# A change to a kernel

A Trainium2 kernel in Tile. Each change is traced through the code before it is run; then its result is given, and at the end why.

## The inputs

From the reference program:

~~~python
D_MODEL = 1024
BATCH = 1
SEQ = 512
DEPTH = 1
CHUNK = 64
N_MEM = 256
EPS = 1e-6
NEG_INF = -1e30
N_NORMS = 6
BRANCH_DIM = D_MODEL // 2
N_BRANCH = 3
HEAD_DIM = 64
A_Q_HEADS = BRANCH_DIM // HEAD_DIM
A_KV_HEADS = 2
A_GROUP = A_Q_HEADS // A_KV_HEADS
A_Q_DIM = A_Q_HEADS * HEAD_DIM
A_KV_DIM = A_KV_HEADS * HEAD_DIM
WINDOW = 128
WINDOW_CHUNKS = WINDOW // CHUNK
ATT_BLOCK = 128
SGU_CHUNK = 128
SGU_GROUPS = 4
SGU_DIM = BRANCH_DIM
SGU_GROUP_DIM = SGU_DIM // SGU_GROUPS
POOL_WINDOWS = (2, 4, 8, 16)
POOL_GROUPS = 4
POOL_DIM = BRANCH_DIM
POOL_GROUP_DIM = POOL_DIM // POOL_GROUPS
IN_SIZES = (A_Q_DIM, A_KV_DIM, A_KV_DIM, SGU_DIM, SGU_DIM, POOL_DIM, N_BRANCH * D_MODEL)
IN_DIM = A_Q_DIM + 2 * A_KV_DIM + 2 * SGU_DIM + POOL_DIM + N_BRANCH * D_MODEL
MEM_HEADS = 4
MEM_HEAD_DIM = 128
MEM_DIM = MEM_HEADS * MEM_HEAD_DIM
D_FF = 4 * D_MODEL
MLA_HEADS = 8
MLA_Q_RANK = 384
MLA_KV_RANK = 256
MLA_NOPE_DIM = 64
MLA_ROPE_DIM = 32
MLA_V_DIM = 64
FOX_HEADS = 8
def setup_inputs(seed=0):
    out = dict(first_inputs(seed))
    for name, value in second_inputs(seed + 1).items():
        if name != "x":
            out[name + "_2"] = value
    return out
def setup_inputs(seed=0):
    import zlib
    import numpy as np
    out = dict(_drawn_inputs(seed))
    spreads = {}
    factors = {'attn_sinks': 8.0,
     'b_ada_2': 8.0,
     'norm1_g_2': 8.0,
     'mla_qa_g_2': 8.0,
     'mla_kva_g_2': 8.0,
     'w_uq_2': 4.902,
     'mla_q_g_2': 8.0,
     'mla_k_g_2': 8.0,
     'fox_q_g_2': 8.0,
     'fox_k_g_2': 8.0,
     'b_f_2': 4.184,
     'norm2_g_2': 8.0}
    for name, (base, spread) in spreads.items():
        noise = np.random.default_rng([zlib.crc32(name.encode()), seed]).standard_normal(out[name].shape)
        drawn = base * np.exp(spread * noise) if base else spread * noise
        out[name] = __import__('jax').numpy.asarray(drawn.astype(out[name].dtype))
    for name, factor in factors.items():
        out[name] = (out[name] * factor).astype(out[name].dtype)
    return out
~~~

## The kernel

This version passes the check below. Parts that the changes do not touch are left out, as marked.

~~~python
import math
from contextlib import ExitStack
import numpy as np
import concourse.bass as bass
import concourse.tile as tile
from concourse import mybir
from concourse._compat import with_exitstack
import concourse._compat as _compat
def _warn_once_fixed(msg, *args, **kwargs):
    kwargs.pop("level", None)
    pass
_compat.warn_once_per_call_stack = _warn_once_fixed
_compat.log.warn_once_per_call_stack = _warn_once_fixed
try:
    import concourse.bass as _b
    _b.log.warn_once_per_call_stack = _warn_once_fixed
except Exception:
    pass
FT = mybir.dt.float32
FR = mybir.dt.float32r
BF = mybir.dt.bfloat16
F16 = mybir.dt.float16
I32 = mybir.dt.int32
U32 = mybir.dt.uint32
AF = mybir.ActivationFunctionType
OP = mybir.AluOpType
AX = mybir.AxisListType
PSUM = bass.MemoryType.PSUM
DRAM = bass.MemoryType.DRAM
S = 512
D = 1024
KT = 8
EPS = 1e-6
NEG = -1e30
P_LAYOUT = [
# ... lines 36 to 44 left out
P_N = _n
C_LAYOUT = [
# ... lines 47 to 54 left out
C_N = _n
# ... lines 56 to 58 left out
    def put(name, a):
        a = np.asarray(a, f)
        c[:, C_COL[name]:C_COL[name] + a.shape[1]] = a
# ... lines 62 to 82 left out
def pack_fm(w, tiles):
    k = w.shape[0] // 128
    cols = np.concatenate(tiles)
    a = w[:, cols].reshape(k, 128, len(tiles), 128)
    return np.ascontiguousarray(a.transpose(2, 1, 0, 3))
def rng_tiles(lo, hi):
    return [np.arange(i, i + 128) for i in range(lo, hi, 128)]
def col(v):
    return np.asarray(v).reshape(-1, 128).T
# ... lines 92 to 98 left out
    tiles = [np.concatenate([np.arange(j * 64, j * 64 + 64), np.arange((4 + j) * 64, (4 + j) * 64 + 64)]) for j in range(4)]
# ... lines 100 to 146 left out
    def put(name, b):
        b = np.asarray(b)
        b = b.reshape(128, -1)
        p[:, P_COL[name]:P_COL[name] + b.shape[1]] = b
# ... lines 151 to 179 left out
def tile_kernel(ctx, tc, I, out):
    nc = tc.nc
    V, A, G, T = nc.vector, nc.scalar, nc.gpsimd, nc.tensor
    per = ctx.enter_context(tc.tile_pool(name="per", bufs=1))
    dram = ctx.enter_context(tc.tile_pool(name="dram", bufs=1, space=DRAM))
# ... lines 185 to 187 left out
    def open_psum(**bufs):
        st = ExitStack()
        pl.psum = st.enter_context(tc.tile_pool(name="psum", bufs=1, space=PSUM, reuse_waits="tile"))
        pl.banks = bufs
        return st
    def ps(name, tag, shape=(128, 512)):
        return pl.psum.tile(list(shape), FT, name=name, tag=tag, bufs=pl.banks[tag])
    x = per.tile([128, KT, S], FT, name="x")
    prm = per.tile([128, P_N], FT, name="prm")
    cst = per.tile([128, C_N], FT, name="cst")
    nc.sync.dma_start(x[:, 0], I["xT"][:, 0])
    nc.sync.dma_start(prm, I["params"])
    def P(name, j=0, n=1):
        return prm[:, P_COL[name] + j:P_COL[name] + j + n]
    def C(name, j=0, n=1):
        return cst[:, C_COL[name] + j:C_COL[name] + j + n]
    ident = C("ident", 0, 128)
    one = C("one")
    def g(name, dt=FT, shape=(128, 512)):
        return pl.g.tile(list(shape), dt, name=name, tag="g")
    def small(name, n, dt=FT):
        if n <= 8:
            return pl.sm.tile([128, n], dt, name=name, tag="s", bufs=40)
        return pl.sm.tile([128, n], dt, name=name, tag="sb", bufs=6)
    def split(h, l, src, scale=None, eng=None):
        if scale is None:
            A.activation(h, src, AF.Copy)
            (eng or V).tensor_tensor(l, src, h.bitcast(FT), op=OP.subtract)
        else:
            A.activation(h, src, AF.Copy, scale=scale)
            V.scalar_tensor_tensor(l, src, scale, h.bitcast(FT), op0=OP.mult, op1=OP.subtract)
    fillers = []
    count = [0]
    def fetch(ap, n=1024, eng=None):
        r = pl.w.tile([128, 1024], FT, name="wr", tag="wr", bufs=pl.nr)
        nc.sync.dma_start(r[:, :n], ap)
        h = pl.w.tile([128, 1024], FR, name="wh", tag="wh", bufs=pl.nh)
        l = pl.w.tile([128, 1024], FR, name="wl", tag="wl", bufs=pl.nh)
        split(h[:, :n], l[:, :n], r[:, :n], eng=eng)
        count[0] += 1
        if fillers and count[0] % 3 == 0:
            fillers.pop(0)()
        return h[:, :n], l[:, :n]
    def mm3(o, pairs):
        n = len(pairs)
        for j, ((wh, wl), (xh, xl)) in enumerate(pairs):
            T.matmul(o, wh, xh, start=j == 0, stop=False)
            T.matmul(o, wh, xl, start=False, stop=False)
            T.matmul(o, wl, xh, start=False, stop=j == n - 1)
    def linear(w, X, tag="mm"):
        h, l = w if isinstance(w, tuple) else fetch(w, len(X) * 128)
        h = h.rearrange("p (k c) -> p k c", c=128)
        l = l.rearrange("p (k c) -> p k c", c=128)
        o = ps("acc", tag)
        mm3(o, [((h[:, j], l[:, j]), X[j]) for j in range(len(X))])
        return o
    def linear2(w, X):
        k = len(X)
        h, l = w if isinstance(w, tuple) else fetch(w, 2 * k * 128)
        h = h.rearrange("p (m k c) -> p m k c", m=2, k=k)
        l = l.rearrange("p (m k c) -> p m k c", m=2, k=k)
        for a in range(2):
            o = ps("acc", "mm")
            mm3(o, [((h[:, a, j], l[:, a, j]), X[j]) for j in range(k)])
            yield o
    def ss_cols(o, sq, rhs):
        for t in range(sq.shape[-1] // 128):
            T.matmul(o[:, t], sq[:, t * 128:(t + 1) * 128], rhs, start=True, stop=True)
    def rsqrt_mean(dst, src, n, inv):
        v = small("vv", n)
        V.tensor_scalar(v, src, inv, EPS, op0=OP.mult, op1=OP.add)
        G.tensor_tensor(dst, v, mhalf[:, :n], op=OP.pow)
    def bcast(r, name, tag="tp", nt=4):
        o = ps(name, tag)
        for t in range(nt):
            T.transpose(o[:, t * 128:(t + 1) * 128], r[:, t:t + 1].to_broadcast([128, 128]), ident)
        return o
    def token_rstd(sq, dim, nt=4, name="rs"):
        o = ps(name + "_p", "tp")
        ov = o[:, :nt].rearrange("p (t c) -> p t c", c=1)
        ss_cols(ov, sq, one)
        r = small(name, nt)
        rsqrt_mean(r, o[:, :nt], nt, 1.0 / dim)
        return r
    class SumSq:
        def __init__(self, width=512, tag="sq"):
            self.acc, self.width, self.tag = None, width, tag
        def add(self, src):
            if self.width == 256:
                q = pl.bd.tile([128, 256], FT, name="sq", tag=self.tag, bufs=3)
            else:
                q = g("sq")
            A.activation(q, src, AF.Square)
            if self.acc is None:
                self.acc = q
            else:
                G.tensor_tensor(self.acc, self.acc, q, op=OP.add)
    st1 = ExitStack()
    pl.sm = st1.enter_context(tc.tile_pool(name="small", bufs=1))
    pl.w = st1.enter_context(tc.tile_pool(name="weights", bufs=1))
    pl.nr, pl.nh = 3, 4
    stg1 = ExitStack()
    pl.bd = stg1.enter_context(tc.tile_pool(name="boundary", bufs=1))
    pl.g = stg1.enter_context(tc.tile_pool(name="generic", bufs=32))
    sta = ExitStack()
    adp = sta.enter_context(tc.tile_pool(name="ada", bufs=1))
    st_ps = open_psum(mm=4, sc=2, tp=2)
    ada = {}
    def ada_unit(c, k):
        def run():
            r = pl.w.tile([128, 1024], FT, name="wr", tag="wr", bufs=pl.nr)
            nc.sync.dma_start(r, I["w_ada"][k * 128:(k + 1) * 128, c * 1024:(c + 1) * 1024])
            if k == 0:
                ada[c] = adp.tile([128, 1024], FT, name="adaacc", tag="adaacc", bufs=1)
                V.tensor_scalar(ada[c], r, silc[:, 0:1], None, op0=OP.mult)
            else:
                V.scalar_tensor_tensor(ada[c], r, silc[:, k:k + 1], ada[c], op0=OP.mult, op1=OP.add)
            if k == KT - 1:
                o = ps("ada_p", "tp")
                for j in range(8):
                    T.matmul(o[:, j:j + 1], ada[c][:, j * 128:(j + 1) * 128], one, start=True, stop=True)
                V.tensor_tensor(mod[:, c * 8:(c + 1) * 8], o[:, :8], P("b_ada", c * 8, 8), op=OP.add)
        return run
    ALL = slice(0, 512)
    HALVES = (slice(0, 256), slice(256, 512))
    class Gained:
        def __init__(self, j0):
            self.j0, self.X, self.R, self.ss = j0, [], None, {}
        def take(self, k, c=ALL):
            if len(self.X) == k:
                self.X.append((g("xh", FR), g("xl", FR)))
            h, l = self.X[k]
            split(h[:, c], l[:, c], x[:, k, c], P("g_norm", self.j0 + k))
            if k == 0:
                self.ss[c.start] = SumSq(c.stop - c.start, "sq2")
            self.ss[c.start].add(x[:, k, c])
        def finish(self, c=ALL):
            n = (c.stop - c.start) // 128
            r = token_rstd(self.ss[c.start].acc, D, nt=n, name="nr")
            rp = bcast(r, "nrb", nt=n)
            if self.R is None:
                self.R = g("R")
            V.tensor_copy(self.R[:, c], rp[:, :n * 128])
            return self.R
    class Collect:
        def __init__(self, j0, c=ALL):
            self.j0, self.c, self.n = j0, c, c.stop - c.start
            self.ys, self.ss = [], SumSq(self.n)
        def take(self, o, keep):
            if keep is not o:
                A.activation(keep, o, AF.Copy)
            self.ss.add(o)
            self.ys.append(keep)
        def finish(self, then):
            r = token_rstd(self.ss.acc, D, nt=self.n // 128, name="pr")
            rp = bcast(r, "prb", nt=self.n // 128)[:, :self.n]
            for k in range(KT):
                t = g("pt_")[:, :self.n]
                V.scalar_tensor_tensor(t, self.ys[k], P("g_norm", self.j0 + k), rp, op0=OP.mult, op1=OP.mult)
                (G if k in (2, 5) else V).tensor_tensor(x[:, k, self.c], x[:, k, self.c], t, op=OP.add)
                then(k, self.c)
    def part(X, c):
        return [(h[:, c], l[:, c]) for h, l in X]
    def linears_halved(ws_, X):
        os_ = [ps("acc", "mm") for _ in ws_]
        for c in HALVES:
            for (h, l), o in zip(ws_, os_):
                h_ = h.rearrange("p (k c) -> p k c", c=128)
                l_ = l.rearrange("p (k c) -> p k c", c=128)
                mm3(o[:, c], [((h_[:, j], l_[:, j]), p) for j, p in enumerate(part(X, c))])
        return os_
    w_first = [fetch(I["w_in"][m]) for m in (10,)]
    for k in range(1, KT):
        nc.sync.dma_start(x[:, k], I["xT"][:, k])
        if k == 2:
            w_first.append(fetch(I["w_in"][11]))
    nc.sync.dma_start(cst, I["consts"])
    w_first += [fetch(I["w_in"][m]) for m in (12, 13)]
    n0 = Gained(0)
    for k in range(KT):
        n0.take(k)
    X = n0.X
    identb = per.tile([128, 128], BF, name="identb")
    V.tensor_copy(identb, ident)
    maskw = per.tile([128, 256], BF, name="maskw")
# ... lines 373 to 375 left out
    maskc = per.tile([128, 128], BF, name="maskc")
    io = per.tile([128, 128], FT, name="io")
    G.iota(io, pattern=[[1, 128]], base=0, channel_multiplier=-1, allow_small_or_imprecise_dtypes=True)
    V.tensor_scalar(maskc, io, 0.0, NEG, op0=OP.is_gt, op1=OP.mult)
    mhalf = per.tile([128, 64], FT, name="mhalf")
    G.memset(mhalf, -0.5)
    mod = per.tile([128, 48], FT, name="mod")
    silc = per.tile([128, 8], FT, name="silc")
    first_p = [linear(w, X) for w in w_first]
    R = n0.finish()
    st2 = ExitStack()
    br = st2.enter_context(tc.tile_pool(name="branches", bufs=1))
    def proj_in(m):
        return linear(I["w_in"][m], X)
    def branch_tiles():
        h = br.tile([128, 4, 512], FR, name="bh", tag="bh", bufs=2)
        l = br.tile([128, 4, 512], FR, name="bl", tag="bl", bufs=2)
        return h, l
    branch = {}
    ws = g("ws").rearrange("p (g i) -> p g i", g=4)
    nc.sync.dma_start(ws, I["w_s"])
    G.memset(ws[64:128, :, 0:64], 0.0)
    bs = g("bs").rearrange("p (g i) -> p g i", g=4)
    nc.sync.dma_start(bs, bass.AP(tensor=I["b_s"].tensor, offset=I["b_s"].offset, ap=[[0, 128], [128, 4], [1, 128]]))
    gs = g("gs")
    nc.sync.dma_start(gs, bass.AP(tensor=I["g_sgu"].tensor, offset=I["g_sgu"].offset, ap=[[0, 128], [1, 512]]))
    def gelu_in(o):
        z = g("suz")
        V.tensor_tensor(z, o, R, op=OP.mult)
        A.activation(z, z, AF.Gelu_apprx_tanh)
        return z
    sv = [gelu_in(o) for o in first_p]
    u = [gelu_in(proj_in(m)) for m in range(6, 10)]
    vn = []
    for t in range(4):
# ... lines 411 to 413 left out
        z = g("vn")
        ss = small("ss", 1)
        A.activation(z, o, AF.Square, accum_out=ss)
        r = small("rsv", 1)
        rsqrt_mean(r, ss, 1, 1.0 / 512)
        V.scalar_tensor_tensor(z, o, r, gs, op0=OP.mult, op1=OP.mult)
        vn.append(z)
    yh, yl = branch[1] = branch_tiles()
    for c in range(4):
        o = ps("sp", "sc")
        for n in range(4):
            T.matmul(o[:, n * 128:(n + 1) * 128], vn[n][:, c * 128:(c + 1) * 128], ws[:, c], start=True, stop=True)
        z = g("spz")
        V.tensor_tensor(z.rearrange("p (n i) -> p n i", n=4), o.rearrange("p (n i) -> p n i", n=4),
                        bs[:, c:c + 1].to_broadcast([128, 4, 128]), op=OP.add)
        V.tensor_tensor(z, z, u[c], op=OP.mult)
        split(yh[:, c], yl[:, c], z)
    A.activation(silc, P("c", 0, 8), AF.Tanh, scale=0.5)
    V.scalar_tensor_tensor(silc, silc, 1.0, P("c", 0, 8), op0=OP.add, op1=OP.mult)
    V.tensor_scalar(silc, silc, 0.5, None, op0=OP.mult)
    for c in range(6):
        for k in range(KT):
            fillers.append(ada_unit(c, k))
    wp = g("wp").rearrange("p (g d) -> p g d", g=4)
    nc.sync.dma_start(wp, I["w_pool"])
    yh, yl = branch[2] = branch_tiles()
    for gi, w in enumerate((2, 4, 8, 16)):
        o = proj_in(14 + gi)
        c = br.tile([128, 528], FT, name="pc", tag="pc", bufs=2)
        G.memset(c[:, :16], 0.0)
        V.tensor_tensor(c[:, 16:], o, R, op=OP.mult)
        a = c
        step, lo = 1, 0
        while step < w:
            lo += step
            b = br.tile([128, 528], FT, name="pb", tag="pb", bufs=2)
            V.tensor_tensor(b[:, lo:], a[:, lo:], a[:, lo - step:528 - step], op=OP.add)
            a = b
            step *= 2
        d = g("pd")
        V.scalar_tensor_tensor(d, a[:, 16:], 1.0 / w, c[:, 16:], op0=OP.mult, op1=OP.subtract)
        f = small("pf", 16)
        V.tensor_tensor(f, a[:, 16:32], C("poolinv", gi * 16, 16), op=OP.mult)
        V.tensor_tensor(d[:, :16], f, c[:, 16:32], op=OP.subtract)
        o = ps("po", "sc")
        T.matmul(o, wp[:, gi], d, start=True, stop=True)
        split(yh[:, gi], yl[:, gi], o, P("pool_scale", gi))
    q = []
    for m in range(5):
        o = proj_in(m)
        d = g("qk")
        V.tensor_tensor(d, o, R, op=OP.mult)
        q.append(d)
    kk = q.pop()
    o = proj_in(5)
    vf = g("vf")
    V.tensor_tensor(vf, o, R, op=OP.mult)
    vt_p = ps("vt_p", "tp")
    for t in range(4):
        T.transpose(vt_p[:, t * 128:(t + 1) * 128], vf[:, t * 128:(t + 1) * 128], ident)
    vt = g("vt")
    A.activation(vt, vt_p, AF.Copy)
    NG = 8
    gate_of = {}
    order = [(n, m) for n in (1, 2, 0) for m in range(KT)]
    merged = []
    def gate(j):
        if j >= len(order):
            return
        n, m = order[j]
        o = proj_in(18 + n * 8 + m)
        t = br.tile([128, 512], FT, name="gate", tag="gate", bufs=NG)
        V.tensor_tensor(t, o, R, op=OP.mult)
        A.activation(t, t, AF.Tanh, scale=0.5)
        gate_of[n, m] = t
    def project(i, n, mps=range(4)):
        bh, bl = branch[n]
        for mp in mps:
            for a, o in enumerate(linear2(I["w_branch"][n * 4 + mp], [(bh[:, k], bl[:, k]) for k in range(4)])):
                m = 2 * mp + a
                gt = gate_of[n, m]
                if i == 0:
                    y = g("merged")
                    V.scalar_tensor_tensor(y, gt, 1.0, o, op0=OP.add, op1=OP.mult)
                    merged.append(y)
                else:
                    V.scalar_tensor_tensor(gt, gt, 1.0, o, op0=OP.add, op1=OP.mult)
                    G.tensor_tensor(merged[m], merged[m], gt, op=OP.add)
                gate(i * 8 + m + NG)
    for j in range(NG):
        gate(j)
    project(0, 1)
    yh, yl = branch[0] = branch_tiles()
    soft = {}
    def win_scores(n, kv):
        c0 = 128 if n == 0 else 0
        rows = slice(kv * 64, kv * 64 + 64)
        out_ = []
        for pr in range(2):
            s = ps("s", "sc").rearrange("p (a k) -> p a k", a=2)
            for a in range(2):
                j = 2 * pr + a
                T.matmul(s[:, a, c0:], q[j][rows, n * 128:(n + 1) * 128],
                         kk[rows, (n - 1) * 128 + c0:(n + 1) * 128], start=True, stop=False)
                T.matmul(s[:, a, c0:], identb, maskw[:, c0:], start=False, stop=True)
            sk = P("sinks", 4 * kv + 2 * pr, 2)
            mx = small("mx", 2)
            V.reduce_max(mx, s[:, :, c0:], axis=AX.X)
            nm = small("nm", 2)
            V.scalar_tensor_tensor(nm, mx, 0.125, sk, op0=OP.mult, op1=OP.max)
            V.tensor_scalar(nm, nm, -1.0, None, op0=OP.mult)
            se = small("se", 2)
            V.tensor_tensor(se, sk, nm, op=OP.add)
            A.activation(se, se, AF.Exp)
            p = g("p").rearrange("p (a k) -> p a k", a=2)
            sm = small("sm", 2)
            for a in range(2):
                A.activation(p[:, a, c0:], s[:, a, c0:], AF.Exp, bias=nm[:, a:a + 1], scale=0.125,
                             accum_out=sm[:, a:a + 1])
            V.tensor_tensor(sm, sm, se, op=OP.add)
            V.reciprocal(sm, sm)
            for a in range(2):
                V.tensor_scalar(p[:, a, c0:], p[:, a, c0:], sm[:, a:a + 1], None, op0=OP.mult)
            out_.append(p)
        soft[n, kv] = out_
    def win_values(n):
        kbs = [1] if n == 0 else [0, 1]
        pts = {}
        for kv in range(2):
            for kb in kbs:
                pp = ps("pt_p", "tp")
                for j in range(4):
                    T.transpose(pp[:, j * 128:(j + 1) * 128], soft[n, kv][j // 2][:, j % 2, kb * 128:(kb + 1) * 128], ident)
                pts[kv, kb] = g("pt")
                if kb == 0:
                    V.tensor_copy(pts[kv, kb], pp)
                else:
                    A.activation(pts[kv, kb], pp, AF.Copy)
        o = ps("o", "tp")
        for kb in kbs:
            b = n - 1 + kb
            for kv in range(2):
                T.matmul(o[kv * 64:kv * 64 + 64], vt[:, b * 128 + kv * 64:b * 128 + kv * 64 + 64], pts[kv, kb],
                         start=kb == kbs[0], stop=kb == kbs[-1], skip_group_check=True)
        split(yh[:, :, n * 128:(n + 1) * 128], yl[:, :, n * 128:(n + 1) * 128], o.rearrange("p (j c) -> p j c", j=4))
    for n in range(4):
        win_scores(n, 0)
        win_scores(n, 1)
        project(1, 2, (n,))
        if n:
            win_values(n - 1)
    win_values(3)
    project(2, 0)
    M = []
    for m in range(KT):
        h, l = g("mh", FR), g("ml", FR)
        split(h, l, merged[m], 0.5)
        M.append((h, l))
    y1 = Collect(8)
    for m in range(KT):
        y1.take(linear(I["w_out"][m], M), g("y"))
    st2.close()
    st2 = ExitStack()
    mp_ = st2.enter_context(tc.tile_pool(name="mem", bufs=1, reuse_waits="tile"))
    mem = mp_.tile([128, KT, 256], FT, name="mem")
    nc.sync.dma_start(mem, I["memT"])
    MX = []
    mh = mp_.tile([128, KT, 256], FR, name="mh_")
    ml = mp_.tile([128, KT, 256], FR, name="ml_")
    mss = SumSq(256)
    for k in range(KT):
        split(mh[:, k], ml[:, k], mem[:, k], P("g_mem", k))
        MX.append((mh[:, k], ml[:, k]))
        mss.add(mem[:, k])
    rm = token_rstd(mss.acc, D, nt=2, name="nmr")
    rm_p = bcast(rm, "nmb", nt=2)
    Rm = mp_.tile([128, 256], FT, name="Rm")
    V.tensor_copy(Rm, rm_p[:, :256])
    mk = mp_.tile([128, 4, 256], FT, name="mk")
    mv = mp_.tile([128, 2, 512], FT, name="mv")
    n2 = Gained(16)
    y1.finish(n2.take)
    X = n2.X
    for m in range(4):
# ... lines 598 to 600 left out
        o = ps("acc", "mm")
        mm3(o[:, :256], [((h[:, j], l[:, j]), MX[j]) for j in range(KT)])
        V.tensor_tensor(mk[:, m], o[:, :256], Rm, op=OP.mult)
    ov = [ps("acc", "mm"), ps("acc", "mm")]
    for kp in range(4):
# ... lines 606 to 608 left out
        for t in range(2):
            tk = slice(t * 128, (t + 1) * 128)
            for a in range(2):
                k = 2 * kp + a
                T.matmul(ov[t], mh[:, k, tk], h[:, a], start=k == 0, stop=False)
                T.matmul(ov[t], ml[:, k, tk], h[:, a], start=False, stop=False)
                T.matmul(ov[t], mh[:, k, tk], l[:, a], start=False, stop=k == KT - 1)
    for t in range(2):
        A.activation(mv[:, t], ov[t], AF.Copy, scale=rm[:, t:t + 1])
    R = n2.finish()
    sc_m = 1.0 / math.sqrt(128)
    OM = []
    qms, pms = {}, {}
    def mem_query(hd):
        o = linear(I["w_q_mem"][hd], X)
        qms[hd] = g("qm")
        V.tensor_tensor(qms[hd], o, R, op=OP.mult)
    def mem_scores(hd):
        p = pms[hd] = mp_.tile([128, 4, 256], FT, name="pm", tag="pm", bufs=2)
        for tp in range(2):
            sm = small("smm", 2)
            nm = small("nmm", 2)
            s = ps("sm_", "sc").rearrange("p (a k) -> p a k", a=2)
            for a in range(2):
                t = 2 * tp + a
                T.matmul(s[:, a], qms[hd][:, t * 128:(t + 1) * 128], mk[:, hd], start=True, stop=True)
            V.reduce_max(nm, s, axis=AX.X)
            V.tensor_scalar(nm, nm, -sc_m, None, op0=OP.mult)
            for a in range(2):
                t = 2 * tp + a
                A.activation(p[:, t], s[:, a], AF.Exp, bias=nm[:, a:a + 1], scale=sc_m, accum_out=sm[:, a:a + 1])
            V.reciprocal(sm, sm)
            for a in range(2):
                t = 2 * tp + a
                V.tensor_scalar(p[:, t], p[:, t], sm[:, a:a + 1], None, op0=OP.mult)
    def mem_values(hd):
        p = pms[hd]
        pts = []
        for kb in range(2):
# ... lines 648 to 653 left out
            else:
                A.activation(pt, pp, AF.Copy)
            pts.append(pt)
        o = ps("om", "tp")
        for kb in range(2):
            T.matmul(o, mv[:, kb, hd * 128:(hd + 1) * 128], pts[kb], start=kb == 0, stop=kb == 1)
        h, l = g("omh", FR), g("oml", FR)
        split(h, l, o)
        OM.append((h, l))
    mem_query(0)
    mem_query(1)
# ... lines 665 to 670 left out
    mem_values(3)
    ys = [g("y") for _ in range(KT)]
    n4 = Gained(32)
    for c in HALVES:
        y3 = Collect(24, c)
        m = 0
        for mp in range(4):
            h, l = fetch(I["w_o_mem"][mp])
            h = h.rearrange("p (m k c) -> p m k c", m=2, k=4)
            l = l.rearrange("p (m k c) -> p m k c", m=2, k=4)
            for a in range(2):
                o = ps("acc", "mm")
                mm3(o[:, c], [((h[:, a, j], l[:, a, j]), p) for j, p in enumerate(part(OM, c))])
                y3.take(o[:, c], ys[m][:, c])
                m += 1
# ... lines 686 to 688 left out
        R = n4.finish(c)
    X = n4.X
# ... lines 691 to 693 left out
    tab = st3.enter_context(tc.tile_pool(name="tables", bufs=1, reuse_waits="tile", side="right"))
    st2 = ExitStack()
    ff = st2.enter_context(tc.tile_pool(name="ffn", bufs=1, reuse_waits="tile"))
    yacc = ff.tile([128, KT, 512], FT, name="yacc")
    MAGIC = 12582912.0
    tabs = {}
    def trig(posf, invf):
        ang = g("ang")
        V.tensor_scalar(ang, posf, invf, None, op0=OP.mult)
        kq = g("kq")
        V.tensor_scalar(kq, ang, 1.0 / (2.0 * math.pi), MAGIC, op0=OP.mult, op1=OP.add)
        V.tensor_scalar(kq, kq, MAGIC, None, op0=OP.subtract)
        c1 = 6.28125
        c2 = float(np.float32(round((2.0 * math.pi - c1) * 2 ** 20) / 2 ** 20))
# ... lines 708 to 712 left out
        A.activation(sn, ang, AF.Sin)
        A.activation(cs, ang, AF.Sin, scale=0.5)
        A.activation(cs, cs, AF.Square)
        V.tensor_scalar(cs, cs, -2.0, 1.0, op0=OP.mult, op1=OP.add)
        return sn, cs
    def table(sn, cs, a, b, sgn, more, name):
        bc = small("bc", 1)
        V.tensor_tensor(bc, b, sgn, op=OP.mult)
        ac = a
        if more is not None:
            ac = small("ac", 1)
            V.tensor_tensor(ac, a, more, op=OP.mult)
        t = tab.tile([128, 512], FT, name=name, tag=name)
        V.tensor_scalar(t, cs, ac, None, op0=OP.mult)
        V.scalar_tensor_tensor(t, sn, bc, t, op0=OP.mult, op1=OP.add)
        tabs[name] = t
    def rotary_tables():
        posi = g("posi", I32)
        nc.sync.dma_start(posi, bass.AP(tensor=I["pos"].tensor, offset=I["pos"].offset, ap=[[0, 128], [1, 512]]))
        posf = g("posf")
        V.tensor_copy(posf, posi)
        sn, cs = trig(posf, C("invf_e"))
        table(sn, cs, P("qa_e"), P("qb_e"), C("sgn_e"), P("ka_e"), "tq_e")
        sn, cs = trig(posf, C("invf_o"))
        table(sn, cs, P("qa_o"), P("qb_o"), C("sgn_o"), P("ka_o"), "tq_o")
        table(sn, cs, P("kpa"), P("kpb"), C("sgn_o"), None, "tk")
    for gr in range(4):
        U = []
        for m in range(8):
            j = gr * 8 + m
            o = first_p[j] if j < len(first_p) else linear(I["w_up"][j], X)
            z = g("uz")
            V.scalar_tensor_tensor(z, o, 0.0, R, op0=OP.max, op1=OP.mult)
            G.tensor_tensor(z, z, z, op=OP.mult)
            h = ff.tile([128, 512], FR, name="uh", tag="uh", bufs=10)
            l = ff.tile([128, 512], FR, name="ul", tag="ul", bufs=10)
            split(h, l, z)
            U.append((h, l))
        if gr == 3:
            break
        for m in range(KT):
            o = linear(I["w_down"][gr * 8 + m], U)
            if gr == 0:
# ... lines 756 to 760 left out
        if gr == 2:
            while fillers:
                fillers.pop(0)()
    class Modulated:
        def __init__(self, gname, sh, scl):
            self.g1 = small("g1", 8)
            self.sh = sh
            V.scalar_tensor_tensor(self.g1, mod[:, scl * 8:scl * 8 + 8], 1.0, P(gname, 0, 8), op0=OP.add, op1=OP.mult)
            self.X, self.ss = [], {}
        def take(self, k, c=ALL):
            if k == 0:
                self.ss[c.start] = SumSq(c.stop - c.start, "sq2")
            self.ss[c.start].add(x[:, k, c])
        def finish(self, c=ALL):
# ... lines 775 to 777 left out
            for k in range(KT):
                if len(self.X) == k:
                    self.X.append(pl.X())
                t = pl.bd.tile([128, 256], FT, name="mt", tag="mt", bufs=3)
# ... lines 782 to 802 left out
    X = m1.X
# ... lines 804 to 807 left out
    at = st2.enter_context(tc.tile_pool(name="attn", bufs=1, reuse_waits="tile"))
    def low_rank(ws_, gname, dim, name):
# ... lines 810 to 816 left out
        r = at.tile([128, 4], FT, name=name + "r", tag=name + "r")
# ... lines 818 to 836 left out
    krot = at.tile([128, 512], FT, name="krot")
# ... lines 838 to 846 left out
    for m in range(4):
        o = ps("acc", "mm")
        mm3(o, [((h[:, m, k], l[:, m, k]), CKV[k]) for k in range(2)])
        zz = at.tile([128, 512], FT, name="kn", tag="kn", bufs=4)
        V.tensor_tensor(zz, o, Rckv, op=OP.mult)
# ... lines 852 to 859 left out
    rk = at.tile([128, 32], FT, name="rk", tag="rk")
# ... lines 861 to 864 left out
    vmla = at.tile([128, 4, 512], FT, name="vmla")
# ... lines 866 to 871 left out
    rf = at.tile([128, 64], FT, name="rf", tag="rf")
# ... lines 873 to 882 left out
    vfox = at.tile([128, 4, 512], FT, name="vfox")
# ... lines 884 to 891 left out
    selb = at.tile([24, 8], BF, name="selb")
    fc = at.tile([24, 512], BF, name="fc", tag="fc")
    nfc = at.tile([24, 512], BF, name="nfc", tag="nfc")
# ... lines 895 to 906 left out
        A.activation(e, e, AF.Exp, scale=-1.0)
        V.tensor_scalar(d, e, 2.0, None, op0=OP.add)
        V.reciprocal(d, d)
        V.tensor_tensor(e, e, d, op=OP.mult)
        V.tensor_tensor(d, e, e, op=OP.mult)
# ... lines 912 to 914 left out
        V.scalar_tensor_tensor(pz, pz, 1.0, e, op0=OP.add, op1=OP.mult)
        V.tensor_scalar(z, z, 0.0, None, op0=OP.min)
# ... lines 917 to 932 left out
    SEG = [0, 128, 384, 768]
    PSEG = [0, 512, 896, 1152]
    ATT = {}
    def scores(i, score, rq):
        bankC, bankA, bankB = ps("sC", "sc"), ps("sA", "sc"), ps("sB", "sc")
        s = [bankA[:, 0:128], bankB[:, 0:256], bankA[:, 128:512], bankC[:, 0:512]]
        p = at.tile([128, 1280], FT, name="ap", tag="ap", bufs=3)
# ... lines 940 to 958 left out
    def values(j, vt_, o):
        pts = []
        for a in range(2):
            p = ATT.pop(2 * j + a)
            pt = at.tile([128, 1280], FT, name="apt", tag="apt", bufs=2)
# ... lines 964 to 986 left out
    def fox_norm(zt, c0, gain, name):
        o = ps("fb_p", "tp")
        rx = g("rx")
        A.activation(rx.rearrange("p (t c) -> p t c", c=64), rf[:, c0:c0 + 8, None].to_broadcast([128, 8, 64]), AF.Copy)
        for t in range(4):
            T.transpose(o[:, t * 128:(t + 1) * 128], rx[:, t * 128:(t + 1) * 128], ident)
        y = g(name)
        if gain is None:
            V.tensor_tensor(y, zt, o, op=OP.mult)
        else:
            V.scalar_tensor_tensor(y, zt, gain, o, op0=OP.mult, op1=OP.mult)
        return y
# ... lines 999 to 1022 left out
        V.tensor_tensor(v, v, rcq, op=OP.mult)
# ... lines 1024 to 1028 left out
        lo, hi = slice(0, 64), slice(64, 128)
        nr, rr = (hi, lo) if a else (lo, hi)
        V.tensor_tensor(kh[nr], kn[j][nr], kb_p[nr], op=OP.mult)
        V.tensor_tensor(kh[rr], krot[rr], kb_p[rr], op=OP.mult)
# ... lines 1033 to 1036 left out
            def score(dst, t):
                T.matmul(dst, qn[:, t * 128:(t + 1) * 128], kn_[:, :(t + 1) * 128], start=True, stop=False)
# ... lines 1039 to 1041 left out
            def score(dst, t):
                n = (t + 1) * 128
                T.matmul(dst, qn[rows, t * 128:(t + 1) * 128], kn_[rows, :n], start=True, stop=False)
                one_hd = selb[:, hd:hd + 1]
                T.matmul(dst, one_hd.to_broadcast([24, 128]), nfc[:, :n], start=False, stop=False)
                T.matmul(dst, fc[:, t * 128:(t + 1) * 128], one_hd.to_broadcast([24, n]), start=False, stop=False)
        scores(i, score, rq)
    O = []
    def pair_values(j):
        o = ps("o2", "mm")
        values(j, vmla if j < 4 else vfox, o)
        h, l = g("oh", FR), g("ol", FR)
        split(h, l, o)
        O.append((h, l))
# ... lines 1056 to 1068 left out
    hx = hs.enter_context(tc.tile_pool(name="h2", bufs=1, reuse_waits="tile", side="right"))
    pl.X = lambda: (hx.tile([128, 512], FR, name="hh", tag="hh", bufs=8),
                    hx.tile([128, 512], FR, name="hl", tag="hl", bufs=8))
# ... lines 1072 to 1084 left out
    X = m2.X
# ... lines 1086 to 1088 left out
    NT, ND = 128, 384
    DENSE = slice(NT, 512)
    stg1 = ExitStack()
    pl.g = stg1.enter_context(tc.tile_pool(name="generic2", bufs=4, reuse_waits="tile"))
    sp = stg1.enter_context(tc.tile_pool(name="sparse", bufs=1, reuse_waits="tile"))
    st_ps = open_psum(mm=3, sc=3, tp=2)
    XD = part(X, DENSE)
    LATE = 40
    AHEAD = [e for e in range(128) if e % 4 < 2]
    NB = len(AHEAD)
    xd = dram.tile([128, KT, S], FT, name="xd")
    nc.sync.dma_start(xd, x)
    Gd = dram.tile([32, 128, 12, 4, 32], FT, name="Gd")
    stash = dram.tile([NB, 128, ND], FT, name="stash")
    def up(w, dst):
        h, l = w
        h = h.rearrange("p (k c) -> p k c", c=128)
        l = l.rearrange("p (k c) -> p k c", c=128)
        o = ps("acc", "mm")[:, :ND]
        mm3(o, [((h[:, j], l[:, j]), XD[j]) for j in range(KT)])
        A.activation(dst, o, AF.Gelu_apprx_tanh)
    def ua():
        return pl.g.tile([128, ND], FT, name="ua", tag="ua")
    st2 = ExitStack()
    rt = st2.enter_context(tc.tile_pool(name="route", bufs=1, reuse_waits="tile"))
    st4 = ExitStack()
    rs = st4.enter_context(tc.tile_pool(name="scores", bufs=1, reuse_waits="tile", side="right"))
    iota = C("iota", 0, 128)
    iota4 = rt.tile([128, 128, 4], F16, name="iota4")
    V.tensor_copy(iota4, iota[:, :, None].to_broadcast([128, 128, 4]))
    iotar = rt.tile([128, 16, 16], BF, name="iotar")
    V.tensor_copy(iotar, iota[:, :16, None].to_broadcast([128, 16, 16]))
    BIGN = -3.0e38
    v16s = [rt.tile([128, 16, 16], FT, name="v16", tag="v16", bufs=4) for _ in range(4)]
    i16s = [rt.tile([128, 16, 16], U32, name="i16", tag="i16", bufs=4) for _ in range(4)]
    for b in range(4):
        QP = []
        for m in range(b * 4, b * 4 + 4):
            o = first_p[m] if m < 3 else linear(I["w_pq"][m], X)
            z = rs.tile([128, 512], FT, name="qp", tag="qp", bufs=8)
            A.activation(z, o, AF.Copy)
            QP.append(z)
        skT = rs.tile([128, 4, 128], FT, name="skT", tag="skT", bufs=2)
        nc.sync.dma_start(skT, I["skT"][:, b * 4:b * 4 + 4])
        for tt in range(4):
            v16, i16 = v16s[tt], i16s[tt]
            o = ps("scp", "sc")
            sc = rs.tile([128, 4, 128], FT, name="scr", tag="scr", bufs=2)
# ... lines 1137 to 1147 left out
    htok = sp.tile([128, 1024], FT, name="htok")
# ... lines 1149 to 1156 left out
    urow, vrow = (sp.tile([128, 128], I32, name=n) for n in ("urow", "vrow"))
    sgate, sdot = (sp.tile([128, 128], FT, name=n) for n in ("sgate", "sdot"))
    ysp = sp.tile([128, 1024], FT, name="ysp")
    v_rows = I["peer_v"].rearrange("a b d -> (a b) d")
    def row_of(table, rows, k):
        r = sp.tile([128, 1024], FT, name="row", tag="row", bufs=NROW)
        G.indirect_dma_start(out=r, out_offset=None, in_=table,
                             in_offset=bass.IndirectOffsetOnAxis(ap=rows[:, k:k + 1], axis=0))
        return r
    def sparse_dot(k, r):
        V.scalar_tensor_tensor(r, r, 1.0, htok, op0=OP.mult, op1=OP.mult, accum_out=sdot[:, k:k + 1])
    def sparse_weight(h):
        c = slice(h * 16, h * 16 + 16)
        A.activation(sdot[:, c], sdot[:, c], AF.Gelu_apprx_tanh)
        V.tensor_tensor(sgate[:, c], sgate[:, c], sdot[:, c], op=OP.mult)
    def sparse_add(k, r):
        if k == 0:
            V.tensor_scalar(ysp, r, sgate[:, 0:1], None, op0=OP.mult)
        else:
            V.scalar_tensor_tensor(ysp, r, sgate[:, k:k + 1], ysp, op0=OP.mult, op1=OP.add)
    NROW, LAG = 4, 3
# ... lines 1178 to 1197 left out
    rg = st4.enter_context(tc.tile_pool(name="gates", bufs=1, reuse_waits="tile", side="right"))
    for tt in range(4):
        v16, i16 = v16s[tt], i16s[tt]
        ib = rt.tile([128, 16, 16], BF, name="ib", tag="ib", bufs=1)
# ... lines 1202 to 1204 left out
        cand = rt.tile([128, 8, 80], FT, name="cand", tag="cand", bufs=1)
# ... lines 1206 to 1210 left out
        ts_ = rt.tile([128, 8, 16], FT, name="ts_", tag="ts_", bufs=1)
        pi = rt.tile([128, 8, 16], U32, name="pi", tag="pi", bufs=1)
# ... lines 1213 to 1218 left out
        def small3(name, dt=FT):
            return rt.tile([128, 128], dt, name=name, tag=name, bufs=1)
        pf, fl, w8, jj, ii = (small3(n) for n in ("pf", "fl", "w8", "jj", "ii"))
        V.tensor_copy(pf, pi.rearrange("p h k -> p (h k)"))
        V.tensor_scalar(fl, pf, 0.125, 1.4375, op0=OP.mult, op1=OP.subtract)
        V.tensor_scalar(fl, fl, MAGIC, MAGIC, op0=OP.add, op1=OP.subtract)
        V.tensor_scalar(w8, pf, 72.0, 0.0, op0=OP.subtract, op1=OP.max)
        V.scalar_tensor_tensor(ii, fl, 0.0, w8, op0=OP.max, op1=OP.add)
        V.scalar_tensor_tensor(jj, fl, -8.0, pf, op0=OP.mult, op1=OP.add)
        V.scalar_tensor_tensor(jj, jj, 8.0, w8, op0=OP.subtract, op1=OP.subtract)
        V.tensor_scalar(fl, pf, 8.0, 8.0, op0=OP.is_ge, op1=OP.mult)
        V.tensor_tensor(jj, jj, fl, op=OP.add)
        V.tensor_scalar(fl, pf, 16.0, 8.0, op0=OP.is_ge, op1=OP.mult)
        V.tensor_tensor(jj, jj, fl, op=OP.subtract)
        iv = ib.rearrange("p (h s) k -> p h s k", s=2)
        E = []
        for side, rank in ((0, ii), (1, jj)):
# ... lines 1236 to 1238 left out
            oh = rt.tile([128, 8, 16, 16], BF, name="oh", tag="oh", bufs=1)
# ... lines 1240 to 1251 left out
        V.reduce_sum(sm, exv, axis=AX.X)
# ... lines 1253 to 1263 left out
        et = rt.tile([128, 2, 128], F16, name="et", tag="et", bufs=2)
        A.activation(et, tp_[:, :256].rearrange("p (a t) -> p a t", a=2), AF.Copy)
        gsc = rt.tile([128, 128], FT, name="gsc", tag="gsc", bufs=2)
        gh, gl = (rt.tile([128, 128], F16, name=n, tag=n, bufs=2) for n in ("gh", "gl"))
        V.tensor_scalar(gsc, tp_[:, 256:384], 16384.0, None, op0=OP.mult)
        V.tensor_copy(gh, gsc)
        V.tensor_tensor(gl, gsc, gh, op=OP.subtract)
        B8 = [128, 2, 128, 4]
        def by_token(v, t):
            return v[:, t:t + 8].rearrange("p (g t) -> p g t", t=4)[:, :, None, :].to_broadcast(B8)
        for bl in range(4):
            stg = rg.tile([128, 128, 32], FT, name="stg", tag="stg", bufs=2)
            for t8 in range(4):
                t = bl * 32 + t8 * 8
                o1, o2, o3 = (rg.tile(B8, F16, name=n, tag=n, bufs=2) for n in ("oh1", "oh2", "oh3"))
# ... lines 1279 to 1306 left out
    ex_ = st2.enter_context(tc.tile_pool(name="experts", bufs=1, reuse_waits="tile"))
    st_ps = open_psum(mm=2, sc=2, keep=4)
    KEEP = (0, 2, 4, 6)
    acc = {m: ex_.tile([128, ND], FT, name="acc%d" % m) for m in range(KT) if m not in KEEP}
    kept = {m: ps("kept", "keep")[:, :ND] for m in KEEP}
    def leave(m, y, c):
        xr = x[:, m, c]
        V.scalar_tensor_tensor(xr, y, mod[:, 40 + m:41 + m], xr, op0=OP.mult, op1=OP.add)
        nc.sync.dma_start(out[:, m, c], xr)
    def sparse_out():
        for m in range(KT):
            o = ps("yt_p", "sc")[:, :NT]
            T.transpose(o, ysp[:, m * 128:(m + 1) * 128], ident)
            leave(m, o, slice(0, NT))
    Gs, As, Ws, VVs, ups = {}, {}, {}, {}, {}
    def gates_load(gr):
        Gs[gr] = ex_.tile([128, 12, 4, 32], FT, name="Gt", tag="Gt", bufs=2)
        nc.sync.dma_start(Gs[gr], Gd[gr])
        for j in range(4):
            if gr * 4 + j in AHEAD:
                As[gr, j] = ua()
                nc.sync.dma_start(As[gr, j], stash[AHEAD.index(gr * 4 + j)])
    def up_load(gr, j):
        ups[gr, j] = fetch(I["peer_u"][gr * 4 + j], eng=G)
    def up_now(gr, j):
        As[gr, j] = ua()
        up(ups.pop((gr, j)), As[gr, j])
    def weigh(gr, j):
        a = As.pop((gr, j))
        V.tensor_tensor(a.rearrange("p (b t) -> p b t", t=32), a.rearrange("p (b t) -> p b t", t=32),
                        Gs[gr][:, :, j], op=OP.mult)
        h = ex_.tile([128, ND], FR, name="ah", tag="ah", bufs=8)
        l = ex_.tile([128, ND], FR, name="al", tag="al", bufs=8)
        split(h, l, a)
        Ws[gr, j] = (h, l)
    def down_load(gr, half, jj, eng=None):
        e2 = gr * 4 + 2 * jj
        n = 2 * half + jj
        r = x[:, 2 * n:2 * n + 2].rearrange("p a c -> p (a c)")
        nc.sync.dma_start(r.rearrange("p (e c) -> p e c", e=2),
                          I["peer_v"][e2:e2 + 2, :, half * 512:half * 512 + 512].rearrange("e p c -> p e c"))
        h = ex_.tile([128, 1024], FR, name="vh", tag="vh", bufs=4)
        l = ex_.tile([128, 1024], FR, name="vl", tag="vl", bufs=4)
        split(h, l, r, eng=eng)
        VVs[gr, half, jj] = (h, l)
    def down(gr, m):
        keep = m in KEEP
        o = kept[m] if keep else ps("po", "sc")[:, :ND]
# ... lines 1355 to 1364 left out
    def collect(gr, m, o):
        if m in KEEP:
            if gr == 31:
                leave(m, o, DENSE)
        elif gr == 0:
            A.activation(acc[m], o, AF.Copy)
        else:
            V.tensor_tensor(acc[m], o, acc[m], op=OP.add)
            if gr == 31:
                leave(m, acc[m], DENSE)
    UP, UPL, WEIGH = {1: 2, 3: 3}, {5: 2, 7: 3}, {0: 0, 1: 1, 3: 2, 5: 3}
    DL1, DL0, DPOOL = {1: 0, 2: 1}, {5: 0, 6: 1}, (2,)
    BACK = {0: (0, 1), 3: (2, 3)}
    DOTS = (1, 2, 1, 2, 1, 0, 0, 1)
# ... lines 1379 to 1419 left out
def kernel(**inputs):
# ... lines 1421 to 1426 left out
    I = {n[3:-5]: nc.dram_tensor(n, a.shape, _mybir.dt.from_np(a.dtype), kind="ExternalInput").ap()
         for n, a in arrays.items()}
    out = nc.dram_tensor("out_0_dram", (128, KT, S), FT, kind="ExternalOutput").ap()
# ... lines 1430 to 1435 left out
~~~

## The check

Each version is built for the chip and then run in the instruction-level simulator with its race detector on. The run must end, and the outputs must be finite and agree with the reference within bounds. A version can fail by a data race, a semaphore race, a deadlock, NaN or inf, wrong values, a read of memory that it has not written, or a refusal by the build. The simulator fills memory that was never written with NaN and refuses most reads of bytes that still belong to an earlier tile. Tile gives a tile its slot at its first write; tiles of one tag take their slots in the order in which the code first writes them, while other ready work may be reordered; a deadlock over slots is found when the kernel is built. The race detector takes semaphore waits and drains, with what follows from them, as order. Queue order serves between TensorE's matmuls and transposes, except in the row-tile case below; on another engine it does not order a compute instruction's write after an earlier compute instruction's read, whatever the distance. It also counts as data races, when nothing orders them, two engines on one PSUM bank and 32-partition quadrant, reads included; two matmuls from different row tiles of one tiling mode into one bank and quadrant; and two Pool instructions in which different Q7 cores both read or both write the same 16 partitions, the cores being counted from each operand's start partition. A wait on an engine's compute instruction covers its earlier compute instructions. Most reads of SBUF or PSUM bytes last written under another tensor's name are refused, padding included.

## Change 1, to the kernel above

~~~diff
--- before.py
+++ after.py
@@ -434,30 +434,6 @@
     for c in range(6):
         for k in range(KT):
             fillers.append(ada_unit(c, k))
-    wp = g("wp").rearrange("p (g d) -> p g d", g=4)
-    nc.sync.dma_start(wp, I["w_pool"])
-    yh, yl = branch[2] = branch_tiles()
-    for gi, w in enumerate((2, 4, 8, 16)):
-        o = proj_in(14 + gi)
-        c = br.tile([128, 528], FT, name="pc", tag="pc", bufs=2)
-        G.memset(c[:, :16], 0.0)
-        V.tensor_tensor(c[:, 16:], o, R, op=OP.mult)
-        a = c
-        step, lo = 1, 0
-        while step < w:
-            lo += step
-            b = br.tile([128, 528], FT, name="pb", tag="pb", bufs=2)
-            V.tensor_tensor(b[:, lo:], a[:, lo:], a[:, lo - step:528 - step], op=OP.add)
-            a = b
-            step *= 2
-        d = g("pd")
-        V.scalar_tensor_tensor(d, a[:, 16:], 1.0 / w, c[:, 16:], op0=OP.mult, op1=OP.subtract)
-        f = small("pf", 16)
-        V.tensor_tensor(f, a[:, 16:32], C("poolinv", gi * 16, 16), op=OP.mult)
-        V.tensor_tensor(d[:, :16], f, c[:, 16:32], op=OP.subtract)
-        o = ps("po", "sc")
-        T.matmul(o, wp[:, gi], d, start=True, stop=True)
-        split(yh[:, gi], yl[:, gi], o, P("pool_scale", gi))
     q = []
     for m in range(5):
         o = proj_in(m)
@@ -473,36 +449,6 @@
         T.transpose(vt_p[:, t * 128:(t + 1) * 128], vf[:, t * 128:(t + 1) * 128], ident)
     vt = g("vt")
     A.activation(vt, vt_p, AF.Copy)
-    NG = 8
-    gate_of = {}
-    order = [(n, m) for n in (1, 2, 0) for m in range(KT)]
-    merged = []
-    def gate(j):
-        if j >= len(order):
-            return
-        n, m = order[j]
-        o = proj_in(18 + n * 8 + m)
-        t = br.tile([128, 512], FT, name="gate", tag="gate", bufs=NG)
-        V.tensor_tensor(t, o, R, op=OP.mult)
-        A.activation(t, t, AF.Tanh, scale=0.5)
-        gate_of[n, m] = t
-    def project(i, n, mps=range(4)):
-        bh, bl = branch[n]
-        for mp in mps:
-            for a, o in enumerate(linear2(I["w_branch"][n * 4 + mp], [(bh[:, k], bl[:, k]) for k in range(4)])):
-                m = 2 * mp + a
-                gt = gate_of[n, m]
-                if i == 0:
-                    y = g("merged")
-                    V.scalar_tensor_tensor(y, gt, 1.0, o, op0=OP.add, op1=OP.mult)
-                    merged.append(y)
-                else:
-                    V.scalar_tensor_tensor(gt, gt, 1.0, o, op0=OP.add, op1=OP.mult)
-                    G.tensor_tensor(merged[m], merged[m], gt, op=OP.add)
-                gate(i * 8 + m + NG)
-    for j in range(NG):
-        gate(j)
-    project(0, 1)
     yh, yl = branch[0] = branch_tiles()
     soft = {}
     def win_scores(n, kv):
@@ -559,11 +505,65 @@
     for n in range(4):
         win_scores(n, 0)
         win_scores(n, 1)
-        project(1, 2, (n,))
         if n:
             win_values(n - 1)
     win_values(3)
-    project(2, 0)
+    NG = 8
+    gate_of = {}
+    order = [(n, m) for n in (1, 0, 2) for m in range(KT)]
+    merged = []
+    def gate(j):
+        if j >= len(order):
+            return
+        n, m = order[j]
+        o = proj_in(18 + n * 8 + m)
+        t = br.tile([128, 512], FT, name="gate", tag="gate", bufs=NG)
+        V.tensor_tensor(t, o, R, op=OP.mult)
+        A.activation(t, t, AF.Tanh, scale=0.5)
+        gate_of[n, m] = t
+    def project(i, n):
+        bh, bl = branch[n]
+        for mp in range(4):
+            for a, o in enumerate(linear2(I["w_branch"][n * 4 + mp], [(bh[:, k], bl[:, k]) for k in range(4)])):
+                m = 2 * mp + a
+                gt = gate_of[n, m]
+                if i == 0:
+                    y = g("merged")
+                    V.scalar_tensor_tensor(y, gt, 1.0, o, op0=OP.add, op1=OP.mult)
+                    merged.append(y)
+                else:
+                    V.scalar_tensor_tensor(gt, gt, 1.0, o, op0=OP.add, op1=OP.mult)
+                    G.tensor_tensor(merged[m], merged[m], gt, op=OP.add)
+                gate(i * 8 + m + NG)
+    for j in range(NG):
+        gate(j)
+    project(0, 1)
+    wp = g("wp").rearrange("p (g d) -> p g d", g=4)
+    nc.sync.dma_start(wp, I["w_pool"])
+    yh, yl = branch[2] = branch_tiles()
+    for gi, w in enumerate((2, 4, 8, 16)):
+        o = proj_in(14 + gi)
+        c = br.tile([128, 528], FT, name="pc", tag="pc", bufs=2)
+        G.memset(c[:, :16], 0.0)
+        V.tensor_tensor(c[:, 16:], o, R, op=OP.mult)
+        a = c
+        step, lo = 1, 0
+        while step < w:
+            lo += step
+            b = br.tile([128, 528], FT, name="pb", tag="pb", bufs=2)
+            V.tensor_tensor(b[:, lo:], a[:, lo:], a[:, lo - step:528 - step], op=OP.add)
+            a = b
+            step *= 2
+        d = g("pd")
+        V.scalar_tensor_tensor(d, a[:, 16:], 1.0 / w, c[:, 16:], op0=OP.mult, op1=OP.subtract)
+        f = small("pf", 16)
+        V.tensor_tensor(f, a[:, 16:32], C("poolinv", gi * 16, 16), op=OP.mult)
+        V.tensor_tensor(d[:, :16], f, c[:, 16:32], op=OP.subtract)
+        o = ps("po", "sc")
+        T.matmul(o, wp[:, gi], d, start=True, stop=True)
+        split(yh[:, gi], yl[:, gi], o, P("pool_scale", gi))
+    project(1, 0)
+    project(2, 2)
     M = []
     for m in range(KT):
         h, l = g("mh", FR), g("ml", FR)
~~~

### Trace

1. Hunks in order.
   - Hunk 1 removes the pool branch from before `q`: `wp`, `branch[2]` (tags `bh`/`bl`), `pc`, `pb`, `pd`, `pf`, and `po` in PSUM tag `sc`.
   - Hunk 2 removes gates, `project` and `project(0, 1)` from before `branch[0]`.
   - Hunk 3 drops `project(1, 2, (n,))` from the window loop and puts gates, `project(0, 1)`, the pool branch, `project(1, 0)` and `project(2, 2)` after `win_values(3)`. `order` becomes `(1, 0, 2)`, and `project` loses `mps`.

2. Do the branch tiles collide in `bh`/`bl`, bufs=2? First writes now run branch[1] (SGU), branch[0] (`win_values(0)`), branch[2] (pool). The first two take the two slots. The third takes branch[1]'s slot, whose last reader is `project(0, 1)`, printed before the pool `split`. branch[0] stays until `project(1, 0)`. No needed tile is displaced.

3. Does Python rebinding redirect a write? `win_values` reads `yh, yl` when called. These are bound to branch[0] before the loop and rebound to branch[2] only after `win_values(3)`. The pool block rebinds `c`, `a`, `b`, `d`, `f`, `o`, `w`, `step`, `lo`, but not `q`, `kk`, `vt`, `X` or `R`. Every window call is over by then.

4. Gate indices.
   - The first loop makes j=0..7, n=1.
   - `project(0, 1)` at m=0 reads gate[1,0] and calls gate(8), which is (0,0); m=7 calls gate(15), (0,7).
   - `project(1, 0)` reads those; m=0 calls gate(16), (2,0), and m=7 calls gate(23), (2,7).
   - `project(2, 2)` reads those; gate(24) and up return at `j >= len(order)`.
   
   With NG=8, each new gate takes the slot of one whose reads are already emitted. `w_branch[n * 4 + mp]` and `18 + n * 8 + m` still use the branch number.

5. Does tag `g`, 32 slots, deadlock in the window? Held are X 16, R 1, q 4, kk 1, vt 1: 23; `vf` is gone after its transposes. n=0 adds four `p` (27), n=1 four more (31). In `win_values(0)` the first `pt` is the 32nd. The transposes for kv=0 are the last readers of soft[0,0], so two slots return for the second `pt`.

6. Middle trip, n=2: soft[1] and soft[2] give 31 again. `win_values(1)` puts pts[0,0] in the 32nd slot. pts[0,1] is a copy of `pp`, whose transposes finish soft[1,0] and release two. For kv=1, 23+2+4+2=31, pts[1,0] makes 32, and the transposes of soft[1,1] free two for pts[1,1]. n=3 repeats this, and `win_values(3)` has only its own four `p`. PSUM `tp` has 2 banks: each `pp` is freed by its copy, and `o` follows. Program order is feasible.

7. The former order held 31 with `merged` before the first `p`, so a 33rd was asked for at the second `p`. It could finish because `project(1, 2, ...)` takes no `g` slot and could be scheduled ahead, releasing X. The new order needs no such help.

8. After the window: 17 held, plus merged 8 is 25, plus `wp` and one `pd` with its successor is 28. X frees after gate(23); then merged 8 plus mh/ml 16 fit.

9. Can fillers stall it? No fetch occurs in the window. A filler's `ada_p` comes after the window's `tp` tiles in tag order, and the window needs no `wr`, `wh` or `adaacc`, so no cycle closes. The number of fetches is unchanged, all fillers still follow `silc`, and the `gr == 2` drain remains.

10. Pool shifts: the first level reads from `a[:, 0:]`, with c[:, :16] memset and c[:, 16:] written. At w=16, `lo` is 1, 3, 7, 15, and each reads from `lo - step` = 0, 1, 3, 7, which the previous level wrote. Two `pb` slots alternate. No unwritten bytes are read.

11. PSUM: do window matmuls of different row tiles now meet in an `sc` bank? kv=0 and kv=1 use separate `s` tiles. Reuse waits for the earlier tile's max and Exp readers, which waited for its matmuls. `po` likewise follows the last Exp. The Trainium skill (PSUM page) makes a shared bank and quadrant hazardous across engines, and these reader waits separate the accesses.

12. Pool engine: `merged[m]` adds and memsets of `c` start at partition 0. The one memset at partition 64, of `ws`, is followed by SGU matmuls, and `merged` is computed from their results, so its adds are behind a wait chain.

13. Values: `merged` sums 1+0+2 instead of 1+2+0. This is an fp32 rounding change only, though routing downstream is somewhat sensitive. Operands, engines and tile sizes are as before, so space does not grow.

14. No fault was found. The riskiest new access is branch[2]'s split into branch[1]'s slot, closed by `project(0, 1)` standing before it; next is the 32-slot `g` peak, closed by the transposes releasing `p`. The forecast is a pass.

Verdict before the run: it passes the check (chance of passing: 90 in 100).

### Result

The version passed the check.

## Why change 1 passed

A near version deadlocked:

~~~text
DeadlockException: Deadlock detected!
Tile bh_969 (needed by I-1156, InstActivation from kernel.py::214) is waiting for a slot of tag 'bh' (without tag= or offset=, a tile's tag is its name) of pool 'branches' (bufs=2); all of that tag's slots are held by bh_510, bh_557.
Tile pt_p_1361 (needed by I-1362, InstMatmult from kernel.py::516) is waiting for a slot of tag 'tp' of pool 'psum' (bufs=2); all of that tag's slots are held by o_1153, o_1270.
[cut]
~~~

From that version to this one (the hunks that bear on the fault; one other is left out):

~~~diff
--- before.py
+++ after.py
@@ -435,28 +435,4 @@
         for k in range(KT):
             fillers.append(ada_unit(c, k))
-    wp = g("wp").rearrange("p (g d) -> p g d", g=4)
-    nc.sync.dma_start(wp, I["w_pool"])
-    yh, yl = branch[2] = branch_tiles()
-    for gi, w in enumerate((2, 4, 8, 16)):
-        o = proj_in(14 + gi)
-        c = br.tile([128, 528], FT, name="pc", tag="pc", bufs=2)
-        G.memset(c[:, :16], 0.0)
-        V.tensor_tensor(c[:, 16:], o, R, op=OP.mult)
-        a = c
-        step, lo = 1, 0
-        while step < w:
-            lo += step
-            b = br.tile([128, 528], FT, name="pb", tag="pb", bufs=2)
-            V.tensor_tensor(b[:, lo:], a[:, lo:], a[:, lo - step:528 - step], op=OP.add)
-            a = b
-            step *= 2
-        d = g("pd")
-        V.scalar_tensor_tensor(d, a[:, 16:], 1.0 / w, c[:, 16:], op0=OP.mult, op1=OP.subtract)
-        f = small("pf", 16)
-        V.tensor_tensor(f, a[:, 16:32], C("poolinv", gi * 16, 16), op=OP.mult)
-        V.tensor_tensor(d[:, :16], f, c[:, 16:32], op=OP.subtract)
-        o = ps("po", "sc")
-        T.matmul(o, wp[:, gi], d, start=True, stop=True)
-        split(yh[:, gi], yl[:, gi], o, P("pool_scale", gi))
     q = []
     for m in range(5):
@@ -563,6 +539,30 @@
         gate(j)
     project(0, 1)
-    project(1, 2)
-    project(2, 0)
+    wp = g("wp").rearrange("p (g d) -> p g d", g=4)
+    nc.sync.dma_start(wp, I["w_pool"])
+    yh, yl = branch[2] = branch_tiles()
+    for gi, w in enumerate((2, 4, 8, 16)):
+        o = proj_in(14 + gi)
+        c = br.tile([128, 528], FT, name="pc", tag="pc", bufs=2)
+        G.memset(c[:, :16], 0.0)
+        V.tensor_tensor(c[:, 16:], o, R, op=OP.mult)
+        a = c
+        step, lo = 1, 0
+        while step < w:
+            lo += step
+            b = br.tile([128, 528], FT, name="pb", tag="pb", bufs=2)
+            V.tensor_tensor(b[:, lo:], a[:, lo:], a[:, lo - step:528 - step], op=OP.add)
+            a = b
+            step *= 2
+        d = g("pd")
+        V.scalar_tensor_tensor(d, a[:, 16:], 1.0 / w, c[:, 16:], op0=OP.mult, op1=OP.subtract)
+        f = small("pf", 16)
+        V.tensor_tensor(f, a[:, 16:32], C("poolinv", gi * 16, 16), op=OP.mult)
+        V.tensor_tensor(d[:, :16], f, c[:, 16:32], op=OP.subtract)
+        o = ps("po", "sc")
+        T.matmul(o, wp[:, gi], d, start=True, stop=True)
+        split(yh[:, gi], yl[:, gi], o, P("pool_scale", gi))
+    project(1, 0)
+    project(2, 2)
     M = []
     for m in range(KT):
~~~

The place most likely to break is tag `bh`/`bl`, `bufs=2`, with three branches. Tile gives slots in the code's order of first writes. The third pair therefore needs every reader of one of the first two pairs to be able to finish without it.

Here the order is `branch[1]`, `branch[0]`, `branch[2]`. `project(0, 1)`, the last reader of `branch[1]`, stands after `win_values(3)` and before the pool `split`. It reads nothing from `branch[2]`, so the slot comes free.

The near version filled `branch[2]` before `branch[0]`, so the third pair was `branch[0]`, whose first write is the split in `win_values(0)`. Its message shows `bh_969` waiting on `bh_510, bh_557`. Tag `tp` is held by `o_1153, o_1270`, window outputs that likely wait for their splits, and `pt_p_1361` waits behind them.

`project(0, 1)` stood after the window. It could not run ahead, likely because its `merged` tiles come after the window's `pt` tiles in the order of tag `g`. The message is cut, so that link is not printed.

The kernel before the change also made `branch[0]` third, but ran `project(0, 1)` before the window.

On a chip. No chip run of this version is shown, and a pass in the simulator leaves that open.

The trace in hindsight. The forecast was right. Step 2 decided it: branch[0] becomes the second pair, and the third pair waits only for `project(0, 1)`. Step 3 supports it, since `win_values` uses the `yh, yl` bound before the pool block. Recounted: 16+1+4+1+1 = 23 held in `g`, 31 with eight `p`, peak 32; 28 in the pool block; gates end at 23; shift starts 0, 1, 3, 7. The slot counts rest on printed lines; step 12's claim of one memset at partition 64 holds for the printed lines only, since some lines of the kernel are left out. The pass settles, for the build and simulator, the doubts over slots, fillers and the changed summation order. Step 7's account of how the former order finished is an inference that no run isolates.

To carry over. When work that fills buffers of one tag is moved, list the tag's first writes in code order. For each write beyond `bufs`, check that the last reader of the tile it displaces can finish without that write, counting other tags whose first-write order may hold that reader back.
